# A change to a kernel

A Trainium2 kernel in raw Bass for eight cores. Each change is traced through the code before it is run; then its result is given, and at the end why.

## The inputs

From the reference program:

~~~python
D_MODEL = 1024
BATCH = 1
SEQ = 1024
DEPTH = 1
GRID_W = 64
CTX_LEN = 256
N_MLA_HEADS = 8
MLA_Q_RANK = 256
MLA_KV_RANK = 128
MLA_NOPE_DIM = 64
MLA_ROPE_DIM = 32
MLA_QK_DIM = MLA_NOPE_DIM + MLA_ROPE_DIM
MLA_V_DIM = 64
N_GLA_HEADS = 4
GLA_DK = 64
GLA_DV = 128
GLA_GATE_RANK = 16
GLA_GATE_NORM = 16.0
GLA_CHUNK = 64
D_FF = 2816
MACARON_WEIGHT = 0.5
Q_BLOCK = 128
ROPE_BASE = 10000.0
EPS = 1e-6
N_MOD = 9
D_MLA_OUT = N_MLA_HEADS * MLA_V_DIM
D_GLA_OUT = N_GLA_HEADS * GLA_DV
D_MIX = D_MLA_OUT + D_GLA_OUT
IN_SPLITS = (MLA_Q_RANK, MLA_KV_RANK + MLA_ROPE_DIM, N_GLA_HEADS * GLA_DK, N_GLA_HEADS * GLA_DK,
             D_GLA_OUT, D_GLA_OUT, 2 * GLA_GATE_RANK)
D_IN = 256 + 160 + 256 + 256 + 512 + 512 + 32
kernel_name = "hybrid_mla_gla_macaron_dit_block"
_drawn_inputs = setup_inputs
def setup_inputs(seed: int = 0) -> dict:
    key = jax.random.key(seed)
    ks = jax.random.split(key, 24)
    f32 = jnp.float32
    nrm = lambda k, shape, s: jax.random.normal(k, shape, f32) * s
    L, D = DEPTH, D_MODEL
    return {
        "x": nrm(ks[0], (BATCH, SEQ, D), 1.0),
        "c": nrm(ks[1], (BATCH, D), 1.0),
        "ctx": nrm(ks[2], (BATCH, CTX_LEN, D), 1.0),
        "c_ctx": nrm(ks[3], (D,), 1.0),
        "w_ada": nrm(ks[4], (L, D, N_MOD * D), 0.5 * D ** -0.5),
        "b_ada": nrm(ks[5], (L, N_MOD * D), 0.02),
        "norm_pre": 1.0 + nrm(ks[6], (L, 3, D), 0.05),
        "norm_post": 1.0 + nrm(ks[7], (L, 3, D), 0.05),
        "ffn1_w_in": nrm(ks[8], (L, D, 2 * D_FF), D ** -0.5),
        "ffn1_w_out": nrm(ks[9], (L, D_FF, D), D_FF ** -0.5),
        "ffn2_w_in": nrm(ks[10], (L, D, 2 * D_FF), D ** -0.5),
        "ffn2_w_out": nrm(ks[11], (L, D_FF, D), D_FF ** -0.5),
        "w_in": nrm(ks[12], (L, D, D_IN), D ** -0.5),
        "mla_q_norm": 1.0 + nrm(ks[13], (L, MLA_Q_RANK), 0.05),
        "mla_w_qb": nrm(ks[14], (L, MLA_Q_RANK, N_MLA_HEADS * MLA_QK_DIM), MLA_Q_RANK ** -0.5),
        "mla_kv_norm": 1.0 + nrm(ks[15], (L, MLA_KV_RANK), 0.05),
        "mla_w_kvb": nrm(ks[16], (L, MLA_KV_RANK, N_MLA_HEADS * (MLA_NOPE_DIM + MLA_V_DIM)), MLA_KV_RANK ** -0.5),
        "gla_w_a_fwd": nrm(ks[17], (L, GLA_GATE_RANK, N_GLA_HEADS * GLA_DK), GLA_GATE_RANK ** -0.5),
        "gla_b_a_fwd": nrm(ks[18], (L, N_GLA_HEADS * GLA_DK), 0.1),
        "gla_w_a_bwd": nrm(ks[19], (L, GLA_GATE_RANK, N_GLA_HEADS * GLA_DK), GLA_GATE_RANK ** -0.5),
        "gla_b_a_bwd": nrm(ks[20], (L, N_GLA_HEADS * GLA_DK), 0.1),
        "gla_norm": 1.0 + nrm(ks[21], (L, GLA_DV), 0.05),
        "w_out": nrm(ks[22], (L, D_MIX, D), D_MIX ** -0.5),
    }
def setup_inputs(seed=0):
    import zlib
    import numpy as np
    out = dict(_drawn_inputs(seed))
    spreads = {}
    factors = {'norm_post': 2.913,
     'mla_q_norm': 8.0,
     'mla_kv_norm': 8.0,
     'gla_b_a_fwd': 6.474,
     'gla_b_a_bwd': 6.363,
     'gla_norm': 20.797}
    for name, (base, spread) in spreads.items():
        noise = np.random.default_rng([zlib.crc32(name.encode()), seed]).standard_normal(out[name].shape)
        drawn = base * np.exp(spread * noise) if base else spread * noise
        out[name] = __import__('jax').numpy.asarray(drawn.astype(out[name].dtype))
    for name, factor in factors.items():
        out[name] = (out[name] * factor).astype(out[name].dtype)
    return out
~~~

## The kernel

This version passes the check below. Parts that the changes do not touch are left out, as marked.

~~~python
from contextlib import ExitStack
import numpy as np
import concourse.bass as bass
from concourse import mybir
CORES = 8
P = 128
D = 1024
DK = D // P
LAT = 1024
CTX = 256
TOK = LAT + CTX
FF = 2816
# ... lines 13 to 16 left out
GH, GDK, GDV, GRANK = 4, 64, 128, 16
GATES = GH * GDK
# ... lines 19 to 21 left out
BANK = 512
# ... lines 23 to 42 left out
def build(nc, x_t, cond, cond_cols, w_shift, w_ada, b_ada, pre, post, f1_in, f1_out, f2_in, f2_out, w_ks, w_tm, w_ow,
          rope_wa, consts_d, mask_d, gnorm_d, w_qb, w_kvb, w_out, out):
    with ExitStack() as ctx:
# ... lines 46 to 141 left out
        kv_own = put("kv_own", [P, 3 * GATES], F32, at=kb(8))
        tm_hi = put("tm_hi", [P, DK, 3 * GATES], F32R, at=kb(11))
        gnorm_row = put("gnorm_row", [P, GDV], F32, at=kb(39))
        gla_zero = put("gla_zero", [P, GATES], F32, at=kb(35))
        gla_tot = put("gla_tot", [P, GATES], F32)
        gla_tf1 = put("gla_tf1", [P, GATES], F32)
        gla_carry = put("gla_carry", [P, GATES], F32)
        la = put("la", [P, 4, 2 * GATES], F32, at=kb(40))
        later = put("later", [P, 4, 2 * GATES], F32)
        kd = put("kd", [P, 4, GH, 2, GDK], F32)
        decayed = put("decayed", [P, 2, 2 * GATES], F32)
        zt = put("zt", [P, 2, 2 * GATES], F32)
        assert plan["at"] == kb(72)
        tm_raw = put("tm_raw", [P, DK, 3 * GATES], F32, at=kb(120))
        tm_lo = put("tm_lo", [P, DK, 3 * GATES], F32R, at=kb(120))
# ... lines 157 to 168 left out
        kv_ring = put("kv_ring", [P, 4, 3 * GATES], F32, at=kb(177))
        zo = put("zo", [P, 4, P], F32, at=kb(153))
# ... lines 171 to 177 left out
        gk = put("gk", [P, 2, P], F32)
# ... lines 179 to 314 left out
        def ada_unit(dve, n):
# ... lines 316 to 321 left out
            if n == len(UNITS) - 1:
                dve.wait_ge(ada_mul, ADA_A + n + 1)
                ada_gains(dve, 2, 5, slice(0, 2), (1,), (0,))
                dve.wait_ge(gains_done, 3)
                ada_gains(dve, 5, 9, slice(0, 1), (2,), (1, 2))
# ... lines 327 to 337 left out
        def ada_a_finish(dve):
            dve.wait_ge(ada_mul, ADA_A)
            dve.wait_ge(consts_in, CONSTS)
            ada_gains(dve, 1, 2, slice(0, 2), (0,), ())
# ... lines 342 to 385 left out
        def norm_square(act, q, n, k):
# ... lines 387 to 396 left out
            elif n == SUMMED and k < 2:
# ... lines 398 to 610 left out
        def product(pe, n, i):
# ... lines 612 to 618 left out
            elif i == 0:
# ... lines 620 to 626 left out
        def context_product(pe, n, tile):
# ... lines 628 to 631 left out
            elif tile:
                pe.wait_ge(s_lo_s, entry(n + 1, 0))
            elif n % 2:
# ... lines 635 to 687 left out
        def u_store(sp, n, b):
# ... lines 689 to 695 left out
            elif b == 1:
                sp.wait_ge(ut_s, turned + 1)
                row(3, u4_f[:, :], 1)
            elif b == 2:
# ... lines 700 to 705 left out
            elif b == 3:
# ... lines 707 to 999 left out
        def y_load(sp, s):
# ... lines 1001 to 1003 left out
            elif s == 1:
                sp.wait_ge(s_lo_s, entry(H, 0))
            elif s == 3:
                sp.wait_ge(p_mm, steps_before(H - 1) + STEP_OF[4] + 1)
            elif s == 5:
                sp.wait_ge(p_mm, steps_before(H - 1) + STEP_OF[5] + 1)
            elif s == 6:
                sp.wait_ge(p_mm, steps_before(H))
            elif s == 7:
                sp.wait_ge(u_s, adds_before(H))
                rows_out(sp, 1, H // 2)
            elif s == 8:
                for b in range(5):
                    rows_out(sp, b, H // 2)
            elif s >= YL + YC_RING:
                y_read(sp, s - YC_RING)
            elif s >= YL:
                y_read(sp, (69, 73, 73, 73, 74, 76)[s - YL])
            elif s >= Y_RING:
# ... lines 1023 to 1066 left out
        def y_claim(pe, q, m):
# ... lines 1068 to 1072 left out
            elif q == 1:
# ... lines 1074 to 1077 left out
            elif q == 2:
# ... lines 1079 to 1083 left out
        def y_latent(pe, s):
# ... lines 1085 to 1088 left out
            for m in range(4):
                if p == 0:
                    y_claim(pe, q, m)
                x = slice(m * P, (m + 1) * P)
# ... lines 1093 to 1098 left out
        def y_context(pe, s):
# ... lines 1100 to 1103 left out
            for m in range(DK):
# ... lines 1105 to 1108 left out
                x = slice(m * P, (m + 1) * P)
# ... lines 1110 to 1122 left out
        def y_add(dve, q, part=range(4)):
            def plus(out, a, b):
                dve.tensor_tensor(out, a, bank[:, b], ALU.add).then_inc(u_s, 1)
            for m in part:
# ... lines 1127 to 1131 left out
                elif q == 2:
                    dve.wait_ge(u_s, U_ADDS + m + 1)
                    plus(low, low, m)
                elif q == 3:
                    dve.wait_ge(u_s, U_ADDS + 4 + m + 1)
                    plus(high, low, 4 + m)
                elif q == 4:
                    dve.wait_ge(u_s, U_ADDS + 8 + m + 1)
                    plus(res[0][:, 4 + m], high, m)
                elif q == 5:
# ... lines 1142 to 1155 left out
        def many(kind, *n):
            return [(kind, i) for i in n]
        TM_LOADS = DK // 2
        TM_ORDER = (1, 2, 3, 4, 5, 6, 7, 0)
        def mixed():
# ... lines 1161 to 1190 left out
            at(C + 7, *many("h", 0, 1))
            at(C + 14, *many("hc", 0, 1))
            at(C + 16, *many("owl", 0, 1))
            at(C + 20, *many("ow", 0, 1))
            order = []
            for s in range(NY):
# ... lines 1197 to 1201 left out
                for x in range(Y_RING, NY):
                    if s == (x - Y_RING if x < YL else (71, 73, 73, 73, 74, 76)[x - YL] if x < YL + YC_RING else
                             x - YC_RING):
                        order.append(("ld", x))
                if YL + 4 <= s + 4 < NY:
                    order.append(("ldu", s + 4))
            parts = [("kq", (c, m, k)) for c in (0, 1) for m in range(2) for k in range(DK)]
            def some(n):
                nonlocal order, parts
                order, parts = order + parts[:n], parts[n:]
            order += [("x", (2, k)) for k in range(DK)] + many("owl", 2, 3) + many("tml", *range(TM_LOADS))
            order += [("sq", (3, 6)), ("ps", (3, 5)), ("sq", (3, 7)), ("ps", (3, 6)), ("ev", 4), ("ev", 5),
                      ("ps", (3, 7)), ("root", 3), ("ev", 6), ("ev", 7), ("own", 0), ("own", 1), *many("owl", 4, 5)]
            for k in range(DK + 2):
                order.append(("sc", (3, k)))
                if k < DK:
                    order.append(("sq", (4, k)))
                if 1 <= k <= DK:
                    order.append(("ps", (4, k - 1)))
                some(1)
            order.append(("root", 4))
            for k in range(DK):
                order.append(("sc", (4, k)))
                if k:
                    order.append(("sq", (5, k - 1)))
                if k >= 2:
                    order.append(("ps", (5, k - 2)))
                some(1)
            order += [("ow", 2), ("sq", (5, DK - 1)), ("ps", (5, DK - 2)), ("ow", 3), ("ps", (5, DK - 1)), ("root", 5),
                      ("ow", 4), ("ow", 5), ("kvc", 0), ("sidec", 0)]
            for r in range(2, 6):
                order += [("own", r), ("owl", r + 4)]
            for k in range(DK + 6):
                if 2 <= k < DK + 4:
                    order.append(("owh", 4 + k))
                if k < DK + 2:
                    order.append(("sc", (5, k)))
                if 3 <= k < DK + 5:
                    order.append(("owd", 3 + k))
                if 2 <= k < DK + 2:
                    order += [("kq", (2, m, k - 2)) for m in range(2)]
                if k >= 4:
                    order.append(("own", 2 + k))
                    if 6 + k < 2 * DK:
                        order.append(("owl", 6 + k))
                if 6 <= k < DK + 5:
                    order.append(("ts", k - 6))
                some(1)
            assert not parts
            order += [("ts", DK - 1), ("kvc", 2), ("sidec", 2), ("oac", 0), ("ogc", 0), ("kvc", 1), ("sidec", 1)]
            return order
        RAW, OW_SLOTS = 4, 4
        MIX = mixed()
        ROWS_AT = {2: (0,), 4: (1,), 6: (2,), 7: (3,)}
# ... lines 1256 to 1268 stand in the diff
            [("t", HEADS - 1), ("pv", HEADS - 2), ("wo", 0), ("wo", 1), ("pv", HEADS - 1), ("g1", 0), ("mT", 0),
             ("wo", 2), ("wo", 3), ("g1", 1)])
        SIDE_ORDER = (1, 3, 2)
        turns, had = {}, [0] * 8
        def turn(name, b):
            turns[name] = b, had[b]
            had[b] += 1
        six = 0
        for kind, i in MIX + STEPS:
            if kind == "y":
                if i == YL:
                    for b in range(4, 8):
                        turn(("yc", b), b)
            elif kind == "own":
                if i % DK == 0:
                    turn(("oa" if i < DK else "og", 0), 6 if i < DK else 7)
            elif kind == "kq":
                c, m, k = i
                if k == 0:
# ... lines 1288 to 1296 stand in the diff
            elif kind in ("z", "E", "S", "T", "kvs", "V", "qT", "pv", "o"):
                turn((kind, i), 6 + six % 2)
                six += 1
            elif kind == "row":
                turn((kind, i, 0), 6)
                turn((kind, i, 1), 7)
        wide, wide_turns = 0, {}
        for kind, i in STEPS:
            if kind in ("q", "K", "s", "t", "mT"):
                wide_turns[kind, i] = (wide % 2, wide // 2)
                wide += 1
        bank_full = [sem(f"bank_full{b}") for b in range(8)]
        bank_free = [sem(f"bank_free{b}") for b in range(8)]
        wide_full = [sem(f"wide_full{b}") for b in range(2)]
        wide_free = [sem(f"wide_free{b}") for b in range(2)]
        def claim(pe, name):
            b, n = turns[name]
            if n:
                pe.wait_ge(bank_free[b], n)
            return bank[:, b]
        def full(eng, name):
            b, n = turns[name]
            eng.wait_ge(bank_full[b], n + 1)
            return bank[:, b]
        def freed(eng, name):
            b, n = turns[name]
            eng.wait_ge(bank_free[b], n + 1)
        def b_full(name):
            return bank_full[turns[name][0]]
        def b_free(name):
            return bank_free[turns[name][0]]
        def kq_bank(name, c):
            t0 = CTX if name == "side" and c == 2 else 0
            return bank[:, turns[name, c][0], t0:t0 + CHUNKS[c][1]]
        def wide_claim(pe, name):
            g, n = wide_turns[name]
            if n:
                pe.wait_ge(wide_free[g], n)
            else:
                for b in range(3 * g, 3 * g + 3):
                    pe.wait_ge(bank_free[b], had[b])
            return bank[:, 3 * g:3 * g + 3]
# ... lines 1339 to 1351 left out
        wq_in, wkv_in, mask_in, rope_in, gnorm_in = (sem(f"{n}_in") for n in ("wq", "wkv", "mask", "rope", "gnorm"))
# ... lines 1353 to 1374 left out
        HALVES = (slice(0, DK // 2), slice(DK // 2, DK))
# ... lines 1376 to 1378 left out
        wa = rope[0:2 * GRANK + 1, 0:2 * GATES]
# ... lines 1380 to 1400 left out
        def later_f(c, i):
            if i == len(SLOTS[c]) - 1:
                return gla_tot[:, :] if c == 2 else gla_zero[:, :]
            return later[:, i, 0:GATES]
        def later_b(c, i):
            if i == 0:
                return (gla_zero[:, :], later[:, 0, GATES:], gla_carry[:, :])[c]
            return later[:, i, GATES:]
# ... lines 1409 to 1426 left out
        def second_sync(sp):
# ... lines 1428 to 1438 left out
            for kind, i in MIX:
                if kind == "ld":
# ... lines 1441 to 1461 left out
            full(sp, ("gk", 7))
# ... lines 1463 to 1474 left out
            wide_done(sp, ("K", HEADS // 2 - 1))
# ... lines 1476 to 1494 left out
        def second_tensor(pe):
# ... lines 1496 to 1501 left out
                last.then_inc(b_full(("h", i)), 1)
            def kq(c, m, k):
                name, w = ("kv", "side")[m], CHUNKS[c][1]
                if k == 0 and not (m and c == 2):
                    claim(pe, (name, c))
                acc = kq_bank(name, c)
                if c == 0 and m == 0 and k == 0:
                    pe.wait_ge(ks_lo_s, KS_LOADS)
                if c == 2:
                    pe.wait_ge(n2.lo, 2 * DK + k + 1)
                elif k == 0:
                    pe.wait_ge(n2.lo, DK * (c + 1))
                x = slice(m * P, (m + 1) * P)
                last = split3(pe, acc, (ks_hi[:, k, x], ks_lo[:, k, x]), (a_hi[c][:, k], a_lo[c][:, k]),
                              k == 0 and (c < 2 or m == 0), k == DK - 1 and (c < 2 or m == 1))
                if k == DK - 1:
                    last.then_inc(b_full((name, c)), 1)
            def own_col(r):
                name, k = ("oa" if r < DK else "og", 0), r % DK
                acc = claim(pe, name) if k == 0 else bank[:, turns[name][0]]
                pe.wait_ge(ow_lo_s, r + 1)
                last = split3(pe, acc, (a_hi[0][:, k, 0:P], a_lo[0][:, k, 0:P]),
                              split_of(KS_LOADS + r)[0:2], k == 0, k == DK - 1)
                last.then_inc(ow_mm if k < DK - 1 else b_full(name), 1)
            def gT(_):
                acc = claim(pe, ("gT", 0))
                pe.wait_ge(own_out, 1)
                for p in range(2):
                    last = pe.transpose(acc[:, p * P:(p + 1) * P], gq_tok[:, p * P:(p + 1) * P], ident)
                last.then_inc(b_full(("gT", 0)), 1)
            def kT(_):
                acc = claim(pe, ("kT", 0))
                freed(pe, ("gk", 0))
                for p in range(2):
                    last = pe.transpose(acc[:, p * P:(p + 1) * P], kv_own[:, p * P:(p + 1) * P], ident)
                last.then_inc(b_full(("kT", 0)), 1)
            def zo_(_):
                acc = claim(pe, ("zo", 0))
                pe.wait_ge(rope_in, 16)
                pe.wait_ge(own_ones, 1)
                pe.wait_ge(ga_out, 1)
                for i in range(4):
# ... lines 1544 to 1553 stand in the diff
                            pe.wait_ge(tm_lo_s, i + 1)
                        last = split3(pe, acc, (a_hi[c][:, k, x], a_lo[c][:, k, x]),
                                      (tm_hi[:, k, cols], tm_lo[:, k, cols]), i == 0, i == DK - 1)
                    last.then_inc(b_full((name, t)), 1)
            def lv(l):
                if l < LEVELS:
                    pe.wait_ge(lv_mul, l + 1)
                else:
                    pe.wait_ge(diag_mul, 1)
                for hh in range(2):
                    acc = claim(pe, ("lv", l, hh))
                    r = slice(64 * hh, 64 * hh + 64)
                    for p in range(2):
                        k_of = gk[r, p] if l == LEVELS else k_lev[r, l % 2, p]
                        last = pe.matmul(acc[:, p * P:(p + 1) * P], k_of, q_lev[r, l % 2, p], start=True, stop=True)
                    last.then_inc(b_full(("lv", l, hh)), 1)
            def z(t):
                acc = claim(pe, ("z", t))
                pe.wait_ge(ga_out, SIDE_ORDER[chunk_of(t)])
                pe.matmul(acc, side[0:2 * GRANK + 1, t * P:(t + 1) * P], wa, start=True, stop=True)\
                    .then_inc(b_full(("z", t)), 1)
            def E(t):
                c, i = index(t)
                acc = claim(pe, ("E", t))
                freed(pe, ("z", SLOTS[c][-1]))
                freed(pe, ("z", SLOTS[c][-2]))
                pe.wait_ge(gla_r, c + 1)
                for d, rest in ((0, later_f(c, i)), (1, later_b(c, i))):
                    x = slice(d * GATES, (d + 1) * GATES)
                    pe.matmul(acc[:, x], tri[:, d], la[:, i, x], start=True, stop=False)
                    last = pe.matmul(acc[:, x], ones[:, :], rest, start=False, stop=True)
                last.then_inc(b_full(("E", t)), 1)
            def T(_):
                acc = claim(pe, ("T", 0))
                pe.wait_ge(gla_r, 2)
                for h in range(GH):
                    last = pe.matmul(acc[0:GDK, h:h + 1], gla_tf1[:, h * GDK:(h + 1) * GDK], ones[:, 0:1], start=True,
                                     stop=True)
                last.then_inc(b_full(("T", 0)), 1)
            def S(c):
                acc = claim(pe, ("S", c))
                pe.wait_ge(kd_out, 2 * SLOTS[c][-1])
                for t in SLOTS[c]:
                    freed(pe, ("gv", t))
                for h in range(GH):
                    for i, t in enumerate(SLOTS[c]):
                        x = slice(GATES + h * GDV, GATES + (h + 1) * GDV)
                        last = pe.matmul(acc[:, h * GDV:(h + 1) * GDV], flat(kd[:, i, h]), kv_tok(t)[:, x],
                                         start=(i == 0), stop=(i == len(SLOTS[c]) - 1))
                last.then_inc(b_full(("S", c)), 1)
            def o(_):
                acc = claim(pe, ("o", 0))
                for hh in range(2):
                    freed(pe, ("lv", LEVELS, hh))
                pe.wait_ge(qd_mul, 4)
                freed(pe, ("S", 2))
                freed(pe, ("gv", 0))
                for h in range(GH):
                    x = acc[:, h * GDV:(h + 1) * GDV]
                    pe.matmul(x, attn[:, h % 2, h // 2], kv_own[:, GATES + h * GDV:GATES + (h + 1) * GDV], start=True,
# ... lines 1614 to 1616 left out
            def kvs(c):
                t0, w, _ = CHUNKS[c]
                acc = claim(pe, ("kvs", c))
                pe.wait_ge(kv_squared, 1)
                pe.matmul(acc[:, 0:w], ones[:, :], kv_sq[:, t0:t0 + w], start=True, stop=True)\
                    .then_inc(b_full(("kvs", c)), 1)
            def qT(_):
                acc = claim(pe, ("qT", 0))
# ... lines 1625 to 1627 left out
                last.then_inc(b_full(("qT", 0)), 1)
            def q(_):
# ... lines 1630 to 1632 left out
                for h in range(HEADS):
                    x = slice(h * P, (h + 1) * P)
# ... lines 1635 to 1638 left out
            def V(t):
                acc = claim(pe, ("V", t))
                pe.wait_ge(wkv_lo_s, 1)
                pe.wait_ge(kvn_lo_s, 1)
                x = slice(t * P, (t + 1) * P)
                split3(pe, acc, (kvn_hi[:, x], kvn_lo[:, x]), (wkv_hi[:, BANK:], wkv_lo[:, BANK:]), True, True)\
                    .then_inc(b_full(("V", t)), 1)
            def K(pr):
                acc = wide_claim(pe, ("K", pr))
                pe.wait_ge(wkv_lo_s, 1)
                pe.wait_ge(kvn_lo_s, 1)
                x = slice(pr * P, (pr + 1) * P)
# ... lines 1651 to 1653 left out
                last.then_inc(w_full(("K", pr)), 1)
            def s(h):
# ... lines 1656 to 1658 left out
                if h % 2:
                    wide_freed(pe, ("K", h // 2))
# ... lines 1661 to 1663 left out
                    last = split3(pe, acc[:, c, 0:w], (q_hi[0:QK, h], q_lo[0:QK, h]),
                                  (k_hi[0:QK, h % 2, t0:t0 + w], k_lo[0:QK, h % 2, t0:t0 + w]), True, True)
                last.then_inc(w_full(("s", h)), 1)
            def t_(h):
                acc = flat(wide_claim(pe, ("t", h)))
                wide_freed(pe, ("s", h))
                for t in range(TILES):
                    x = slice(t * P, (t + 1) * P)
                    last = pe.transpose(acc[:, x], probs[:, h % 2, x], ident)
                last.then_inc(w_full(("t", h)), 1)
            def pv(h):
                acc = claim(pe, ("pv", h))
                wide_freed(pe, ("t", h))
                freed(pe, ("V", TILES - 1))
                freed(pe, ("V", TILES - 2))
                x = slice(h * VD, (h + 1) * VD)
                for t in range(TILES):
                    k = slice(t * P, (t + 1) * P)
                    both = acc[:, 0:2 * VD].rearrange("p (a v) -> p a v", v=VD)
                    pe.matmul(both, p_hi[h % 2][:, k], v_parts[:, :, t, x], start=t == 0, stop=False)
                    last = pe.matmul(acc[:, 0:VD], p_lo[h % 2][:, k], v_hi[:, t, x], start=False, stop=t == TILES - 1)
                last.then_inc(b_full(("pv", h)), 1)
            def row(i):
                pe.wait_ge(gains_done, 4)
                col = (gain_post[:, 1], gain_pre[:, 2], mods[:, 6], gain_post[:, 2])[i]
                for half in range(2):
                    acc = claim(pe, ("row", i, half))
                    for k in range(4):
                        last = pe.matmul(acc[:, k * P:(k + 1) * P],
                                         col[:, 4 * half + k, 0:1].to_broadcast([P, P]), ident, start=True, stop=True)
                    last.then_inc(b_full(("row", i, half)), 1)
            def turned(acc, src):
                for k in range(DK):
                    last = pe.transpose(acc[:, k * P:(k + 1) * P], src[:, k * P:(k + 1) * P], ident)
                return last
            def mT(_):
                acc = flat(wide_claim(pe, ("mT", 0)))
                for name in (("pv", HEADS - 1), ("pv", HEADS - 2), ("o", 0)):
                    freed(pe, name)
                turned(acc, mix).then_inc(w_full(("mT", 0)), 1)
            def skip(_):
# ... lines 1705 to 1711 stand in the diff
            assert wide % 2 == 0
            pe.wait_ge(wide_free[0], wide // 2)
            y = flat(bank[:, 0:2])
            for k in range(DK):
                pe.wait_ge(wo_lo_s, k + 1)
                pe.wait_ge(m_lo_s, 1)
                for c in range(2):
                    x = slice(c * BANK, (c + 1) * BANK)
                    last = split3(pe, y[:, x], (m_hi[:, k], m_lo[:, k]), (wo_hi[k % WO][:, x], wo_lo[k % WO][:, x]),
                                  k == 0, k == DK - 1)
                last.then_inc(wo_mm, 1)
            for x in range(2):
                pe.wait_ge(own_sum, x + 2)
                for k in range(4):
                    last = pe.transpose(bank[:, 3 + x, k * P:(k + 1) * P], tmp[:, x * BANK + k * P:x * BANK + (k + 1) * P],
                                        ident)
                last.then_inc(aT_mm, 1)
            def hidden2(g):
                acc = bank[:, g % 2]
                if g >= 2:
                    pe.wait_ge(u2_s, g - 1)
                for k in range(DK):
                    if k % 4 == 0:
                        if g == 0:
                            pe.wait_ge(m_lo_s, 2 + k // 4)
                        pe.wait_ge(g1_lo_s, 2 * g + 1 + k // 4)
                    last = split3(pe, acc, (m_hi[:, k], m_lo[:, k]), (g1_hi[g % 2][:, k], g1_lo[g % G_SLOTS][:, k]),
                                  k == 0, k == DK - 1)
                last.then_inc(h2_mm, 1)
            def turn2(g):
                pe.wait_ge(u2_s, g + 1)
                acc = bank[:, 2 + g % 2]
                if g >= 2:
                    pe.wait_ge(u2_lo_s, g - 1)
                for i in range(2):
                    last = pe.transpose(acc[:, i * P:(i + 1) * P], u2[:, g % 2, i * P:(i + 1) * P], ident)
                last.then_inc(t2_mm, 1)
            def project2(g):
                pe.wait_ge(u2_lo_s, g + 1)
                for i in range(2):
                    pe.wait_ge(g2_lo_s, 2 * g + 1 + i)
                    for c in range(2):
                        x = slice(c * BANK, (c + 1) * BANK)
# ... lines 1755 to 1769 left out
        def second_scalar(act):
# ... lines 1771 to 1779 left out
            def h(i):
                if i == 0:
                    act.wait_ge(n2.scaled, 2 * DK)
                    full(act, ("h", 1))
                src = full(act, ("h", i))
                copy(h_tok[:, i * BANK:(i + 1) * BANK], src).then_inc(b_free(("h", i)), 1)
            def kv(c):
                t0, w, _ = CHUNKS[c]
                full(act, ("side" if c == 2 else "kv", c))
                copy(kvx[:, t0:t0 + w], kq_bank("kv", c)).then_inc(b_free(("kv", c)), 1)
            def side_(c):
                t0, w, _ = CHUNKS[c]
                full(act, ("side", c))
                copy(side[0:2 * GRANK, t0:t0 + w], kq_bank("side", c)[0:2 * GRANK]).then_inc(ga_out, 1)
            def oa(_):
                src = full(act, ("oa", 0))
                copy(own[:, 0:BANK], src).then_inc(own_out, 1)
                act.wait_ge(own_out, 1)
                link(act, "act", act.activation(src[:, 0:QRANK], src[:, 0:QRANK], ACT.Square, accum_out=stat("qa")))
                root("qa", QRANK).then_inc(b_free(("oa", 0)), 1)
            def og(_):
                src = full(act, ("og", 0))
                act.activation(gg, src, ACT.Silu).then_inc(b_free(("og", 0)), 1)
                act.preload_act_table_set(EXP_LN)
            def ts(i):
                k = TM_ORDER[i]
                if i == 0:
                    act.wait_ge(n2.scaled, 4 * DK)
                if k == 7:
                    act.wait_ge(n2.scaled, 5 * DK + 3)
                if k == 0:
                    own_read(act, 3 * OW_SLOTS)
                landed, loads = tm_in[k // 2]
                act.wait_ge(landed, 16 * (loads + 1))
                copy(tm_hi[:, k], tm_raw[:, k]).then_inc(tm_hi_s, 1)
            def gT(_):
                src = full(act, ("gT", 0))
                copy(flat(gq[:, :, :]), src[:, 0:2 * P]).then_inc(b_free(("gT", 0)), 1)
            def kT(_):
                src = full(act, ("kT", 0))
                copy(flat(gk[:, :, :]), src[:, 0:2 * P]).then_inc(b_free(("kT", 0)), 1)
            def zo_(_):
# ... lines 1822 to 1833 stand in the diff
                if l < LEVELS:
                    act.wait_ge(lv_dif, l + 1)
                    d = flat(diff[:, l % 2])
                    act.activation(d, d, ACT.Exp, scale=1 / GATE_NORM).then_inc(lv_exp, 1)
            def qd(_):
                act.wait_ge(zo_cum, 2)
                act.activation(flat(zo[:, :, :]), flat(cum[:, :, :]), ACT.Exp, scale=1 / GATE_NORM).then_inc(qd_exp, 1)
            def z(t):
                if t == 1:
                    full(act, ("gk", 3))
                if t > 2:
                    freed(act, ("z", t - 2))
                src = full(act, ("z", t))
                softplus(zt[:, t % 2], src).then_inc(z_sp, 1)
            def E(t):
                if t > 2:
                    act.wait_ge(kd_out, 2 * (t - 2))
                src = full(act, ("E", t))
                act.activation(decayed[:, t % 2], src, ACT.Exp, scale=1 / GATE_NORM).then_inc(b_free(("E", t)), 1)
            def T(_):
                src = full(act, ("T", 0))
                act.activation(stat("decay", 0, GH)[0:GDK], src[0:GDK, 0:GH], ACT.Exp, scale=1 / GATE_NORM)\
                    .then_inc(b_free(("T", 0)), 1)
            def kvs(c):
                t0, w, _ = CHUNKS[c]
                if c == 0:
                    full(act, ("gk", 7))
                    for x in (("kv", 0), ("kv", 1), ("side", 2)):
                        freed(act, x)
                    act.activation(kv_sq[:, :], kvx[:, :], ACT.Square).then_inc(kv_squared, 1)
                src = full(act, ("kvs", c))
                r = kv_r[:, t0:t0 + w]
                link(act, "act", act.activation(r, src[:, 0:w], ACT.Ln, bias=eps[:, :], scale=1.0 / KVRANK))
                act.activation(r, r, ACT.Exp, scale=-0.5).then_inc(b_free(("kvs", c)), 1)
            def wq(_):
                act.wait_ge(wq_in, 16)
                full(act, ("gk", 7))
                copy(wq_hi[:, :, :], wq_raw[:, :, :]).then_inc(wq_hi_s, 1)
            def wkv(_):
                act.wait_ge(wkv_in, 16)
                for hh in range(2):
                    freed(act, ("lv", LEVELS, hh))
                act.wait_ge(qd_mul, 4)
                copy(wkv_hi[:, :], wkv_raw[:, :]).then_inc(wkv_hi_s, 1)
            def qT(_):
                freed(act, ("qT", 0))
                copy(qn_hi[:, :, :], qn[:, :, :]).then_inc(qn_hi_s, 1)
            def kvn(_):
# ... lines 1882 to 1888 left out
            def rot(_):
# ... lines 1890 to 1893 left out
            def V(t):
                src = full(act, ("V", t))
                copy(v_hi[:, t], src).then_inc(v_hi_s, 1)
            def K(pr):
                src = wide_done(act, ("K", pr))
# ... lines 1899 to 1903 left out
            def exp(h):
# ... lines 1905 to 1912 left out
                if h >= 2:
                    full(act, ("pv", h - 2))
                copy(p_hi[h % 2][:, :], src).then_inc(p_hi_s, 1)
            def o(_):
                src = full(act, ("o", 0))
                junk = flat(kd[:, 0, 0])
                for h in range(GH):
                    link(act, "act", act.activation(junk, src[:, h * GDV:(h + 1) * GDV], ACT.Square,
                                                    scale=GDK ** -0.5, accum_out=stat("o", h)))
                r = stat("o", 0, GH)
                link(act, "act", act.activation(r, r, ACT.Ln, bias=eps[:, :], scale=1.0 / GDV))
                act.activation(r, r, ACT.Exp, scale=-0.5).then_inc(o_root, 1)
            def row(i):
                if i == 0:
                    freed(act, ("o", 0))
                for half in range(2):
                    src = full(act, ("row", i, half))
                    dst = rows[:, i] if i < 3 else row_last[:, :]
                    copy(dst[:, half * BANK:(half + 1) * BANK], src).then_inc(b_free(("row", i, half)), 1)
            def mT(_):
                src = wide_done(act, ("mT", 0))[:, 0:D]
                copy(flat(m_hi[:, :, :]), src).then_inc(m_hi_s, 1)
            def wo(k):
                if k == 0:
                    act.wait_ge(wo_in, 16 * DK)
                    full(act, ("pv", HEADS - 2))
                if k == WO - 1:
                    full(act, ("pv", HEADS - 1))
                if k >= WO:
                    act.wait_ge(wo_mm, k - WO + 1)
                copy(wo_hi[k % WO][:, :], wo_raw[:, k]).then_inc(wo_hi_s, 1)
            def g1_high(g, halves=HALVES):
                if halves[0] is HALVES[0]:
                    loaded(act, g1_in, g)
                    if g == 0:
                        wide_done(act, ("s", HEADS - 1))
                    if g == 1:
                        act.wait_ge(wo_lo_s, DK)
                    if g >= 2:
                        act.wait_ge(h2_mm, g - 1)
                for x in halves:
# ... lines 1954 to 1960 stand in the diff
                hi, _, src = split_of(KS_LOADS + r)
                act.wait_ge(raw_in[(KS_LOADS + r) % RAW], 16 * ((KS_LOADS + r) // RAW + 1))
                if r >= OW_SLOTS:
                    own_read(act, r - OW_SLOTS)
                copy(hi, src).then_inc(ow_hi_s, 1)
            def scaled_(x):
                n, k = x
                kind, c = n2.steps[n]
                if kind == "pre" and 1 <= k <= DK:
                    norm_high(act, n2, c, k - 1)
            mix_do = {"w": lambda s: y_high(act, s), "sq": lambda x: norm_square(act, n2, *x),
                      "pa": lambda x: y_copy(act) if x[0] == 0 else None, "root": lambda n: norm_root(act, n2, n), "sc": scaled_, "hc": h, "ow": own_high, "owh": own_high, "kvc": kv,
                      "sidec": side_, "oac": oa, "ogc": og, "ts": ts}
            act.preload_act_table_set(EXP_LN)
            for kind, i in MIX:
                mix_do.get(kind, skip)(i)
            for kind, i in STEPS:
                do.get(kind, skip)(i)
            for k in range(4, DK):
                wo(k)
            def g2_high(g):
                loaded(act, g2_in, g)
                if g == 0:
                    act.wait_ge(wo_mm, DK)
                if g >= 2:
                    act.wait_ge(y2_mm, g - 1)
                copy(g2_hi[:, g % 2], g2_raw[g % G_SLOTS][:, :, :]).then_inc(g2_hi_s, 1)
            y = flat(bank[:, 0:2])
            act.wait_ge(wo_mm, DK)
            act.activation(sq_junk[:, :], y, ACT.Square, accum_out=stat("y")).then_inc(own_sq, 1)
            act.wait_ge(own_sq, 1)
            root("y", D).then_inc(own_root, 1)
            g2_high(0)
            act.wait_ge(own_sum, 1)
            link(act, "act", act.activation(sq_junk[:, :], h_tok[:, :], ACT.Square, accum_out=stat("h")))
            root("h", D).then_inc(own_root, 1)
            act.preload_act_table_set("silu_and_others")
            for x in range(2):
                act.wait_ge(aT_mm, x + 1)
                copy(flat(m_hi[:, HALVES[x]]), bank[:, 3 + x]).then_inc(m_hi_s, 1)
            g1_high(1)
# ... lines 2002 to 2034 left out
        def second_vector(dve, minus, own_low):
            def side_(c):
# ... lines 2037 to 2040 left out
                r, sine = slice(NOPE, QK), slice(QK, P)
# ... lines 2042 to 2056 left out
            def zo_(_):
                src = full(dve, ("zo", 0))
                dve.wait_ge(zo_sp, 1)
                logs = flat(diff[:, 0])
                dve.scalar_tensor_tensor(out=logs, in0=src, scalar=0.0, in1=flat(zo[:, :, :]), op0=ALU.min,
                                         op1=ALU.subtract).then_inc(b_free(("zo", 0)), 1)
                freed(dve, ("zo", 0))
# ... lines 2064 to 2069 left out
            def ld(l):
# ... lines 2071 to 2074 left out
                if l == LEVELS:
                    for hh in range(2):
                        full(dve, ("lv", l - 2, hh))
                    freed(dve, ("gT", 0))
# ... lines 2079 to 2089 left out
            def lv(l):
                if l == 1:
                    dve.wait_ge(filled, CONST_FILLS + 4)
                for hh in range(2):
                    src = full(dve, ("lv", l, hh))[:, 0:2 * P]
                    dst = flat(attn[:, hh])
                    if l:
                        freed(dve, ("lv", l - 1, hh))
# ... lines 2098 to 2100 left out
                    ins.then_inc(b_free(("lv", l, hh)), 1)
# ... lines 2102 to 2108 left out
            def qd(_):
                dve.wait_ge(qd_exp, 1)
                q_of = q_dec[:, :, :].rearrange("p (a b) t -> p a b t", b=2)
                for d in range(2):
                    for hh in range(2):
                        r = slice(64 * hh, 64 * hh + 64)
                        dve.tensor_tensor(q_of[64 * d:64 * d + 64, :, hh], zo[r, 2 * d:2 * d + 2], gq[r],
                                          ALU.mult).then_inc(qd_mul, 1)
            def z(t):
# ... lines 2118 to 2120 left out
                if c and i == 0:
                    full(dve, ("E", t - 1))
                    full(dve, ("E", t - 2))
                dve.scalar_tensor_tensor(out=la[:, i], in0=src, scalar=0.0, in1=zt[:, t % 2], op0=ALU.min,
                                         op1=ALU.subtract).then_inc(b_free(("z", t)), 1)
            def R(c):
                m = len(SLOTS[c])
                before, after = slice(0, GATES), slice(GATES, 2 * GATES)
# ... lines 2129 to 2146 left out
            def E(t):
                c, i = index(t)
                freed(dve, ("E", t))
                freed(dve, ("gk", t))
                if c and i == 0:
                    full(dve, ("S", c - 1))
                k_of = kv_tok(t)[:, 0:GATES].rearrange("p (h k) -> p h k", k=GDK)
                for d in range(2):
                    e = decayed[:, t % 2, d * GATES:(d + 1) * GATES].rearrange("p (h k) -> p h k", k=GDK)
                    dve.scalar_tensor_tensor(out=kd[:, i, :, d], in0=k_of, scalar=flag(d, t), in1=e, op0=ALU.mult,
                                             op1=ALU.mult).then_inc(kd_out, 1)
            def S(c):
                src = full(dve, ("S", c))
                whole = flat(state[:, :, :])
                if c:
                    freed(dve, ("S", c - 1))
# ... lines 2163 to 2165 left out
                elif c == 1:
                    freed(dve, ("T", 0))
# ... lines 2168 to 2172 left out
                ins.then_inc(b_free(("S", c)), 1)
            def o(_):
# ... lines 2175 to 2178 left out
                for h in range(GH):
                    x = slice(h * GDV, (h + 1) * GDV)
# ... lines 2181 to 2184 left out
            def kvn(_):
                for c in range(NCH):
                    freed(dve, ("kvs", c))
# ... lines 2188 to 2191 left out
            def wq(_):
                dve.wait_ge(wq_hi_s, 1)
                minus(wq_lo[:, :, :], wq_raw[:, :, :], wq_hi[:, :, :]).then_inc(wq_lo_s, 1)
            def wkv(_):
                dve.wait_ge(wkv_hi_s, 1)
                minus(wkv_lo[:, :], wkv_raw[:, :], wkv_hi[:, :]).then_inc(wkv_lo_s, 1)
            def qT(_):
                src = full(dve, ("qT", 0))
                full(dve, ("gk", 7))
                for k in range(2):
                    ins = dve.tensor_scalar(qn[:, k], src[:, k * P:(k + 1) * P], qk_norm[:, k:k + 1], None, ALU.mult)
                ins.then_inc(b_free(("qT", 0)), 1)
                dve.wait_ge(qn_hi_s, 1)
                minus(qn_lo[:, :, :], qn[:, :, :], qn_hi[:, :, :]).then_inc(qn_lo_s, 1)
            def q(_):
                src = wide_done(dve, ("q", 0))[:, 0:HEADS * P].rearrange("p (h t) -> p h t", t=P)
                r, sine = slice(NOPE, QK), slice(QK, P)
# ... lines 2209 to 2216 left out
            def V(t):
                src = full(dve, ("V", t))
                dve.wait_ge(v_hi_s, t + 1)
                minus(v_lo[:, t], src, v_hi[:, t]).then_inc(b_free(("V", t)), 1)
            def K(pr):
                src = wide_done(dve, ("K", pr))
                for hh in range(2):
                    dve.wait_ge(k_hi_s, 2 * pr + hh + 1)
                    minus(k_lo[0:NOPE, hh], src[hh * NOPE:(hh + 1) * NOPE, 0:TOK], k_hi[0:NOPE, hh])\
                        .then_inc(w_free(("K", pr)) if hh else k_lo_s, 1)
# ... lines 2227 to 2234 left out
            def pv(h):
# ... lines 2236 to 2238 left out
                x = slice(h * VD, (h + 1) * VD)
# ... lines 2240 to 2279 left out
            do = {"zo": zo_, "ld": ld, "g1": lambda i: g1_low(0, (i,)), "lv": lv, "G": G, "qd": qd, "z": z, "R": R,
                  "E": E, "S": S, "o": o, "kvn": kvn, "wq": wq, "wkv": wkv, "qT": qT, "q": q, "V": V, "K": K,
# ... lines 2282 to 2284 left out
            for kind, i in STEPS:
                do.get(kind, skip)(i)
# ... lines 2287 to 2307 left out
            for x in range(2):
                cols = slice(x * BANK, (x + 1) * BANK)
                dve.scalar_tensor_tensor(out=tmp[:, cols], in0=tmp[:, cols], scalar=stat("h"), in1=rows[:, 2, cols],
# ... lines 2311 to 2338 left out
        def second_pool(pool):
# ... lines 2340 to 2361 left out
            freed(pool, ("gT", 0))
            freed(pool, ("kT", 0))
            for l in range(LEVELS):
                s = P // 2 >> l
                pool.wait_ge(lv_exp, l + 1)
                if l >= 2:
                    for hh in range(2):
                        full(pool, ("lv", l - 2, hh))
                f, b = (halves(flat(diff[:, l % 2, 2 * d:2 * d + 2]), s) for d in range(2))
                q, k, ql, kl = (halves(flat(x), s) for x in (gq[:, :, :], gk[:, :, :], q_lev[:, l % 2], k_lev[:, l % 2]))
# ... lines 2372 to 2470 left out
def lay_out(x, c, ctx, c_ctx, w_ada, b_ada, norm_pre, norm_post, ffn1_w_in, ffn1_w_out, ffn2_w_in, ffn2_w_out, w_in,
# ... lines 2472 to 2476 left out
    a["w_ada"] = w_ada[0][:, D:].T.reshape(8 * DK, P, D)
# ... lines 2478 to 2484 left out
    at = np.cumsum([0, QRANK, KVRANK, ROPE, GATES, GATES, GH * GDV, GH * GDV, 2 * GRANK])
# ... lines 2486 to 2502 left out
    wa = np.zeros((2 * GRANK + 1, 2 * GATES), w_in.dtype)
    wa[:GRANK, :GATES], wa[GRANK:2 * GRANK, GATES:] = gla_w_a_fwd[0], gla_w_a_bwd[0]
# ... lines 2505 to 2507 left out
    for core in range(CORES):
        order = (np.arange(LAT) + core * P) % LAT
        own = {"x_t": np.concatenate([x[0][order], ctx[0]]).T.reshape(DK, P, TOK).transpose(1, 0, 2)}
        table = rope_table()[:, order]
        table[:2 * GRANK + 1, :2 * GATES] = wa
# ... lines 2513 to 2542 left out
~~~

## The check

Each version is built for the chip and then run in the instruction-level simulator with its race detector on. The run must end, and the outputs must be finite and agree with the reference within bounds. A version can fail by a data race, a semaphore race, a deadlock, NaN or inf, wrong values, a read of memory that it has not written, or a refusal by the build. The simulator fills memory that was never written with NaN and refuses most reads of bytes that still belong to an earlier tile.

## Change 1, to the kernel above

~~~diff
--- before.py
+++ after.py
@@ -1256,13 +1256,14 @@
         STEPS = (
             [("tm", 0), ("gT", 0), ("zo", 0), ("kT", 0), ("ld", 0), ("ld", 1), ("tm", 1), ("lv", 0), ("ld", 2), ("G", 0),
              ("tm", 2), ("lv", 1), ("ld", 3), ("tm", 3), ("lv", 2), ("ld", 4)] +
-            [("z", 1), ("z", 2), ("lv", 3), ("ld", 5), ("z", 3), ("R", 0), ("tm", 4)] + many("E", 1, 2, 3) +
+            [("z", 1), ("z", 2), ("lv", 3), ("ld", 5), ("tmv", 4), ("z", 3), ("R", 0), ("tmk", 4)] + many("E", 1, 2, 3) +
             [("lv", 4), ("ld", 6), ("tm", 5), ("S", 0), ("z", 4), ("z", 5), ("lv", 5), ("ld", 7), ("tm", 6), ("z", 6),
-             ("z", 7), ("lv", 6), ("R", 1), ("lv", 7), ("qd", 0), ("tm", 7)] + many("E", 4, 5, 6, 7) +
-            [("kvs", 0), ("kvs", 1), ("tm", 8), ("T", 0), ("S", 1), ("z", 8), ("z", 9), ("kvs", 2), ("qT", 0), ("R", 2),
-             ("wq", 0), ("wkv", 0), ("kvn", 0), ("tm", 9), ("rot", 0), ("K", 0), ("q", 0)] + many("E", 8, 9) +
-            many("V", 0, 1) + [("s", 0)] + many("V", 2, 3) + [("max", 0), ("exp", 0), ("S", 2)] + many("V", 4, 5) +
-            [("s", 1)] + many("V", 6, 7) + [("max", 1), ("exp", 1)] + many("V", 8, 9) + [("K", 1), ("t", 0), ("o", 0)] +
+             ("z", 7), ("lv", 6), ("R", 1), ("tm", 7), ("lv", 7), ("qd", 0)] + many("E", 4, 5, 6, 7) +
+            [("tmv", 8), ("kvs", 0), ("kvs", 1), ("tmk", 8), ("T", 0), ("S", 1), ("tmv", 9), ("z", 8), ("z", 9), ("tmk", 9),
+             ("kvs", 2), ("qT", 0), ("R", 2), ("wq", 0), ("wkv", 0), ("kvn", 0), ("rot", 0), ("q", 0)] +
+            many("E", 8, 9) + [("K", 0)] + many("V", 0, 1) + [("s", 0)] + many("V", 2, 3) +
+            [("max", 0), ("exp", 0), ("S", 2)] + many("V", 4, 5) +
+            [("s", 1)] + many("V", 6, 7) + [("max", 1), ("exp", 1), ("K", 1)] + many("V", 8, 9) + [("t", 0), ("o", 0)] +
             [x for h in range(2, HEADS) for x in [("s", h), ("max", h)] +
              ([("K", h // 2 + 1), ("exp", h), ("pv", h - 2), ("t", h - 1)] if h % 2 and h < HEADS - 1 else
               [("exp", h), *many("row", *ROWS_AT.get(h, ())), ("t", h - 1), ("pv", h - 2)])] +
@@ -1288,9 +1289,11 @@
                     turn((("kv", "side")[m], c), ((2, 4, 2), (3, 5, 2))[m][c])
             elif kind in ("h", "gT", "zo", "kT"):
                 turn((kind, i), {"h": 2 + i, "gT": 4, "zo": 5, "kT": 4}[kind])
-            elif kind == "tm":
-                turn(("gv", i), 2 * (i % 2))
-                turn(("gk", i), 2 * (i % 2) + 1)
+            elif kind in ("tm", "tmv", "tmk"):
+                if kind != "tmk":
+                    turn(("gv", i), 2 * (i % 2))
+                if kind != "tmv":
+                    turn(("gk", i), 2 * (i % 2) + 1)
             elif kind == "lv":
                 turn(("lv", i, 0), 4)
                 turn(("lv", i, 1), 5)
@@ -1544,10 +1547,11 @@
                     last = pe.matmul(acc[:, i * P:(i + 1) * P], wa[:, i * P:(i + 1) * P],
                                      side[0:2 * GRANK + 1, 0:P], start=True, stop=True)
                 last.then_inc(b_full(("zo", 0)), 1)
-            def tm(t):
+            def tm(t, parts=("gv", "gk")):
                 c = chunk_of(t)
                 x = slice(t * P - CHUNKS[c][0], (t + 1) * P - CHUNKS[c][0])
-                for name, cols in (("gv", slice(GATES, 3 * GATES)), ("gk", slice(0, GATES))):
+                for name in parts:
+                    cols = slice(GATES, 3 * GATES) if name == "gv" else slice(0, GATES)
                     acc = claim(pe, (name, t))[:, 0:cols.stop - cols.start]
                     for i, k in enumerate(TM_ORDER):
                         if t == 0:
@@ -1705,7 +1709,8 @@
                 pass
             do = {"h": h, "kq": lambda x: kq(*x), "own": own_col, "y": lambda s: y_product(pe, s), "ps": lambda x: norm_sum(pe, n2, *x),
                   "sum": lambda n: norm_total(pe, n2, n), "gT": gT, "kT": kT, "zo": zo_,
-                  "tm": tm, "lv": lv, "z": z, "E": E, "T": T, "S": S, "o": o, "kvs": kvs, "qT": qT, "q": q, "V": V,
+                  "tm": tm, "tmv": lambda t: tm(t, ("gv",)), "tmk": lambda t: tm(t, ("gk",)),
+                  "lv": lv, "z": z, "E": E, "T": T, "S": S, "o": o, "kvs": kvs, "qT": qT, "q": q, "V": V,
                   "K": K, "s": s, "t": t_, "pv": pv, "row": row, "mT": mT}
             for kind, i in MIX + STEPS:
                 do.get(kind, skip)(i)
@@ -1822,12 +1827,16 @@
                 src = full(act, ("zo", 0))
                 softplus(flat(zo[:, :, :]), src).then_inc(zo_sp, 1)
             def tm(t):
+                tmv(t)
+                tmk(t)
+            def tmv(t):
                 if t == 1:
                     act.wait_ge(ow_lo_s, 2 * DK)
                 if t > 4:
                     full(act, ("S", chunk_of(t - 4)))
                 src = full(act, ("gv", t))
                 copy(kv_tok(t)[:, GATES:], src).then_inc(b_free(("gv", t)), 1)
+            def tmk(t):
                 src = full(act, ("gk", t))
                 copy(kv_tok(t)[:, 0:GATES], src[:, 0:GATES]).then_inc(b_free(("gk", t)), 1)
             def ld(l):
@@ -1954,7 +1963,7 @@
                     copy(g1_hi[g % 2][:, x], g1_raw[g % G_SLOTS][:, x]).then_inc(g1_hi_s, 1)
             def skip(_):
                 pass
-            do = {"gT": gT, "kT": kT, "zo": zo_, "tm": tm,
+            do = {"gT": gT, "kT": kT, "zo": zo_, "tm": tm, "tmv": tmv, "tmk": tmk,
                   "ld": ld, "g1": lambda i: g1_high(0, HALVES[i:i + 1]), "qd": qd, "z": z, "E": E, "T": T, "kvs": kvs, "wq": wq, "wkv": wkv, "qT": qT, "kvn": kvn,
                   "q": q, "rot": rot, "V": V, "K": K, "exp": exp, "t": t_, "o": o, "row": row, "mT": mT, "wo": wo}
             def own_high(r):
~~~

### Trace

1. The diff, hunk by hunk.
 - STEPS: tile 4 becomes `("tmv", 4), ("z", 3), ("R", 0), ("tmk", 4)`. `("tm", 7)` moves ahead of `("lv", 7)`. Tiles 8 and 9 are split, `tmv 8` goes ahead of `kvs 0`, `K 0` goes behind `q 0` and `E 8, 9`, and `K 1` goes ahead of `V 8, 9`.
 - Turns: `tmv` takes only gv's turn on bank 0 or 2, and `tmk` only gk's on bank 1 or 3.
 - Tensor `tm(t, parts)`: loops over the named parts. Tensor `do` gains two entries.
 - Scalar: `tm` becomes `tmv` plus `tmk`. The ring wait `full(act, ("S", chunk_of(t - 4)))` stays in `tmv`. Scalar `do` gains both.

2. Turn counts for banks 0 to 3. `tm 7` gives gv7 on bank 2 and gk7 on bank 3. `tmv 8` and `tmk 8` give bank 0 then bank 1, and tile 9 gives banks 2 and 3. Each name gets exactly one turn, and gv of a tile is always issued ahead of its gk. The per-bank sequences for gv and gk are those of the unsplit order, so the `bank_free` counts agree.

3. Tensor `tm` with `parts`. `cols` is 256..768 for gv (512 columns, one bank) and 0..256 for gk. The default tuple keeps the old order, and `("gv",)` is a proper one-element tuple. The operands are unchanged and legal.

4. Does tile 4 break anything? Scalar `tmv(4)` tests `t > 4`, which is false, so it only waits for gv4's bank and copies. Before it, the tensor queue holds only `lv 3` and the z items. Scalar `z(3)` needs `freed(act, ("z", 1))`, which comes from the vector engine's `z(1)`, already queued ahead. `tmk(4)` then copies gk4. The consumer `E(4)` on the vector engine waits `freed(dve, ("gk", t))`, and `S(1)` waits `freed(pe, ("gv", t))`. The four-slot ring first needs reuse at tile 5. Closed.

5. Does `tm 7` ahead of `lv 7` hang? Scalar `tmv(7)` waits `full(act, ("S", chunk_of(3)))`, that is S 0. On the tensor queue S 0 follows `tm 5`, long before `tm 7`. `S(0)` waits `kd_out` 6, from E 1, 2, 3, all queued earlier, so tile 3's readers are finished as well. No wait points forward.

6. Tile 8. Which S does `tmv(8)` wait for? `chunk_of(4)`: the z, R and E groups in STEPS put tiles 4..7 in chunk 1 (`R 1` follows `z 7`; `la` has four slots), so the wait is `full(act, ("S", 1))`.
 - Turns on banks 6/7 alternate by `six`. `full` asks for n + 1 increments of that bank's `bank_full`, where n counts the turns given to that bank before S 1. Those earlier turns supply at most n, so only the matmuls of `S(1)` itself satisfy the wait.

7. Is S 1 reachable on the tensor queue while the scalar engine sits in that wait? Tensor order after `E 7`: `tmv 8`, `kvs 0`, `kvs 1`, `tmk 8`, `T 0`, `S 1`.
 - `tmv 8`: `claim` waits for gv6's release of bank 0. The scalar engine performed it in `tm(6)`. It passes, and the product signals bank 0.
 - `kvs 0`: `acc = claim(pe, ("kvs", c))`, then `pe.wait_ge(kv_squared, 1)`.
 - The printed increment of `kv_squared` is in scalar `kvs`, under `if c == 0:`: `act.activation(kv_sq[:, :], kvx[:, :], ACT.Square).then_inc(kv_squared, 1)`.

8. Where does the scalar engine reach that increment? It walks the same STEPS by `do.get(kind, skip)(i)`. After `E 7` comes `tmv 8`, then `kvs 0`. The wait on S 1 stands ahead of the Square in the scalar engine's own instruction stream, and a semaphore wait is not passed by later instructions of that stream.
 - Scalar: blocked at `full(act, ("S", 1))`, needs tensor `S 1`.
 - Tensor: blocked at `pe.wait_ge(kv_squared, 1)` in `kvs 0`, ahead of `S 1`, needs scalar `kvs 0`.
 This is a cycle of two.

9. Does the old order have the same cycle? It had `kvs 0`, `kvs 1`, `tm 8`, `T 0`, `S 1`. The scalar engine did the Square before its wait on S 1, and the tensor engine passed `kvs`, `tm 8` and `T 0` to S 1 without needing anything from the scalar engine beyond that wait: in the old `tm 8`, gv8 and gk8 only claim banks released by tile 6. The cycle is new, made by putting `tmv 8` first.

10. Can another engine break it? The vector engine only supplies `kd_out` and bank releases, not `kv_squared` or S 1's `bank_full`. The 16 or so left-out lines of `STEPS` consumers on vector and pool cannot move the tensor stream past its own wait. A `kv_squared` increment elsewhere would have to be an unseen second one, and the printed one is the instruction that writes `kv_sq`.

11. Remaining places. `tmv 9` waits S 1 again, with S 1 now queued before it, so it adds nothing. `q 0` ahead of `K 0` swaps wide groups 0 and 1. Both go through `wide_claim` and `wide_turns`, while the bodies of `rot` and `q` are partly left out. `wide % 2` is unchanged in count. All of this lies behind the hang.

12. Weighing. No race or illegal operand shows ahead of tile 8. The cycle between scalar `tmv 8` and tensor `kvs 0` depends on no timing and holds on every schedule, on all eight cores. The forecast is that the kernel stops there, with the tensor engine waiting for `kv_squared` and the scalar engine for S 1.

Verdict before the run: it deadlocks (chance of passing: 3 in 100).

### Result

The version deadlocked.

~~~text
DeadlockException: Deadlock detected!
simulate(): machine quiescent with 11 timeline(s) still parked — deadlock:
  Core 0: PE waits for ACT, ACT waits for PE.
  Core 0: PE is stuck at I-10178 (Matmult, kernel.py:1625): kv_squared (Sem214) is 0 and must be >= 1. ACT I-3829 (Activation, kernel.py:1872) would add 1, but comes 4 instructions after I-3823, where ACT is stuck.
  Core 0: ACT is stuck at I-3823 (EventSemaphore, just before kernel.py:1777): bank_full6 (Sem168) is 10 and must be >= 12. PE I-10181 (Matmult, kernel.py:1625) would add 1, but comes 2 instructions after I-10178, where PE is stuck; 18 more instructions would add to it.
  Core 0: DVE is stuck at I-14116 (EventSemaphore, just before kernel.py:2178): bank_full6 (Sem168) is 10 and must be >= 12. PE I-10181 (Matmult, kernel.py:1625) would add 1, but comes 2 instructions after I-10178, where PE is stuck; 18 more instructions would add to it.
  Core 0: PL is stuck at I-2114 (TensorTensor, kernel.py:2387): rot_hi (Sem227) is 0 and must be >= 1. ACT I-3880 (Activation, kernel.py:1777) would add 1, but comes 32 instructions after I-3823, where ACT is stuck; 1 more instruction would add to it.
  Core 0: SP is stuck at I-1407 (DMACopy, kernel.py:1469): bank_free6 (Sem176) is 10 and must be >= 21. DVE I-14120 (TensorScalarPtr, kernel.py:2178) would add 1, but comes 4 instruction
~~~

## Trying a fix

Step 8 found this cycle: PE waits for `kv_squared` >= 1 at line 1625; ACT, before line 1777, needs `bank_full6` 12 against 10, `kvs 1` and `S 1` being the missing two. `kvs 0` and `kvs 1` must both precede `tmv 8`, since `S(1)` also claims the bank that scalar `kvs(1)` frees. The message's SP line is cut.

~~~diff
--- before.py
+++ after.py
@@ -1260,5 +1260,5 @@
             [("lv", 4), ("ld", 6), ("tm", 5), ("S", 0), ("z", 4), ("z", 5), ("lv", 5), ("ld", 7), ("tm", 6), ("z", 6),
              ("z", 7), ("lv", 6), ("R", 1), ("tm", 7), ("lv", 7), ("qd", 0)] + many("E", 4, 5, 6, 7) +
-            [("tmv", 8), ("kvs", 0), ("kvs", 1), ("tmk", 8), ("T", 0), ("S", 1), ("tmv", 9), ("z", 8), ("z", 9), ("tmk", 9),
+            [("kvs", 0), ("kvs", 1), ("tmv", 8), ("tmk", 8), ("T", 0), ("S", 1), ("tmv", 9), ("z", 8), ("z", 9), ("tmk", 9),
              ("kvs", 2), ("qT", 0), ("R", 2), ("wq", 0), ("wkv", 0), ("kvn", 0), ("rot", 0), ("q", 0)] +
             many("E", 8, 9) + [("K", 0)] + many("V", 0, 1) + [("s", 0)] + many("V", 2, 3) +
~~~

Scalar now runs the Square and frees both kvs banks before its ring wait, so tensor can pass `T 0` and reach `S 1`. No turn on any bank changes. Tile 9 then claims banks released by tile 7 and adds no forward wait. The risk is a second fault hidden behind the hang, above all around the swapped `q 0` and `K 0`, whose bodies are partly left out; it is the smaller share. Chance of passing: 84 in 100.

The patched version passed the check.

The run confirms that the reordered `STEPS` ends and agrees with the reference; it was not run on a chip. The patch cures the cycle and keeps the wait for S 1. It gives up `tmv 8` ahead of `kvs 0` on PE as well, and with `tmk 8` directly behind it tile 8's split has no effect. "must both precede `tmv 8`" is true of ACT's order only: PE could keep its own. The printed code shows no second place to mend.

## Why change 1 failed

An engine stops at its own unmet wait, and no increment behind that wait can come. Both the code and the message show it. Before the change, `kvs 0` and `kvs 1` stood ahead of `tm 8` in `STEPS`, so ACT had made both of its contributions before it waited for S 1. The Trainium skill's "Debugging Trainium Hangs" lists unsatisfiable semaphore waits as a cause of hangs, so a chip would hang too (not run).

The trace in hindsight. The forecast of a deadlock was right. Steps 6 to 8 decided it.

Step 9 is false in "without needing anything from the scalar engine beyond that wait". PE's `kvs 0` needs `kv_squared` from ACT, and S 1, on bank 6 after `kvs 1`, needs ACT's release `.then_inc(b_free(("kvs", c)), 1)`.

Step 10 is false in "only supplies `kd_out` and bank releases": the vector engine also increments `qd_mul`, `wq_lo_s` and others. Its "16 or so left-out lines" is a guess; far more are left out in the vector and pool code.

The message settles step 10's doubt about a second increment of `kv_squared`: it names one ACT Activation, behind the stuck wait. Step 11 left the swap of `q 0` and `K 0` open behind the hang; the patched version keeps that swap and passed.

To carry over. When one step of a shared schedule is split or moved, follow every wait inside it to its new place and check, per engine, that no increment another engine needs before it can satisfy that wait now stands behind it.
